# A change to a kernel

A Trainium2 kernel in Tile. Each change is traced through the code before it is run; then its result is given, and at the end why.

## The inputs

From the reference program:

~~~python
D_MODEL = 1024
BATCH = 1
SEQ = 2048
DEPTH = 1
G_GROUPS = 8
G_WIDTH = 512
G_HEAD = G_WIDTH // G_GROUPS
CHUNK = 128
R_WIDTH = 512
R_HEAD = 64
R_HEADS = R_WIDTH // R_HEAD
DECAY_LORA = 32
AAA_LORA = 32
GATE_LORA = 96
D_FF = 4 * D_MODEL
ALPHA = (2.0 * DEPTH) ** 0.25
BETA = (8.0 * DEPTH) ** -0.25
LN_EPS = 1e-5
GN_EPS = 64e-5
R_SHIFT_COLS = 3 * R_WIDTH + DECAY_LORA + AAA_LORA + GATE_LORA
IN_COLS = 2 * G_WIDTH + R_SHIFT_COLS + 2 * D_MODEL
kernel_name = 'hybrid_gmlp_rwkv7_deepnorm_adaln'
_first_inputs = setup_inputs
~~~

The reference program's inputs, by name, type and shape:

~~~text
x: float32 [1, 2048, 1024]
c: float32 [1, 1024]
w_ada: float32 [1, 1024, 6144]
b_ada: float32 [1, 6144]
w_in: float32 [1, 1024, 4768]
b_in: float32 [1, 4768]
g_ln_v: float32 [1, 512]
b_ln_v: float32 [1, 512]
w_spatial: float32 [1, 8, 128, 128]
b_spatial: float32 [1, 8, 128]
mu_shift: float32 [1, 1696]
w0: float32 [1, 512]
w_decay_up: float32 [1, 32, 512]
a0: float32 [1, 512]
w_aaa_up: float32 [1, 32, 512]
w_gate_up: float32 [1, 96, 512]
k_k: float32 [1, 512]
k_a: float32 [1, 512]
r_k: float32 [1, 8, 64]
gn_gain: float32 [1, 512]
gn_bias: float32 [1, 512]
w_branch_a: float32 [1, 512, 1024]
w_branch_b: float32 [1, 512, 1024]
w_out: float32 [1, 1024, 1024]
b_out: float32 [1, 1024]
ln1_g: float32 [1, 1024]
ln1_b: float32 [1, 1024]
w_ff1: float32 [1, 1024, 4096]
b_ff1: float32 [1, 4096]
w_ff2: float32 [1, 4096, 1024]
b_ff2: float32 [1, 1024]
ln2_g: float32 [1, 1024]
ln2_b: float32 [1, 1024]
~~~

## The kernel

This version passes the check below. Parts that the changes do not touch are left out, as marked.

~~~python
from contextlib import ExitStack
from itertools import chain
import concourse.bass as bass
import concourse.tile as tile
from concourse import mybir
from concourse.masks import make_identity
F32 = mybir.dt.float32
F32R = mybir.dt.float32r
AF = mybir.ActivationFunctionType
ALU = mybir.AluOpType
AX = mybir.AxisListType
PSUM = bass.MemoryType.PSUM
DRAM = bass.MemoryType.DRAM
P = 128
D = 1024
S = 2048
KT = D // P
TB = 512
NB = S // TB
HB = 128
C = 64
NC = HB // C
GW = 512
RW = 512
NP = 4
DFF = 4096
LN_EPS = 1e-5
GN_EPS = 64e-5
ALPHA = 2.0 ** 0.25
WB = 3
HC = 4
ORDERED = {mybir.EngineType.PE}
# ... lines 33 to 37 left out
Y_L = 6
Y_INV = 2.5
Y_T = 12
Y_C = 2
Y_G = 8
Y_A1 = 2
Y_A2 = 3
# ... lines 45 to 48 left out
Y_O = 1
Y_M = 8
# ... lines 51 to 53 left out
Y_ML = 1
Y_LN = 7
Y_H = 6
Y_Z2 = 7
Y_Z = 4
Y_T1 = 2
Y_L2 = 3
LA = 1
NF = 2
NL = 4
S_H = 'a'
S_H2 = 'v'
S_F = 'a'
KAPPA = 0.6065306597126334
FW = C + 96 + 6 * P
VCOLS = {}
# ... lines 70 to 79 left out
NV = _n
class Body:
    def __init__(self, tc, A, out, dbg=None, nblocks=NB):
        self.tc, self.nc, self.A, self.out = tc, tc.nc, A, out
        self.dbg = dbg or {}
        self.nblocks = nblocks
        with ExitStack() as ctx:
            self.ctx = ctx
            self.main()
    def pool(self, ctx, name, bufs=1, **kw):
        return ctx.enter_context(self.tc.tile_pool(name=name, bufs=bufs, **kw))
    def dump(self, key, ap):
        if key in self.dbg:
            self.nc.sync.dma_start(out=self.dbg[key], in_=ap)
    def main(self):
        nc, ctx = self.nc, self.ctx
        self.const = self.pool(ctx, "const")
        self.wp = self.pool(ctx, "wp")
        self.work = self.pool(ctx, "work")
        self.zp = self.pool(ctx, "zp")
        self.xp = self.pool(ctx, "xp")
        self.spill = {}
        self.ps = self.pool(ctx, "ps", space=PSUM)
        self.dr = self.pool(ctx, "dr", bufs=2, space=DRAM)
        with self.tc.manual_schedule(engines=ORDERED):
            self.run()
    def run(self):
# ... lines 107 to 112 left out
        right.close()
        self.rp = self.pool(self.right, "r0", side="right", reuse_waits="tile")
        def fill():
            yield from self.proj_rwkv(0)
            yield from self.uv(0)
            if nb > 1:
                yield from self.gates(0, then=lambda j: self.load_h_part(1, j))
                yield from self.proj_rwkv(1)
                yield from self.uv(1)
                yield from self.gates(1)
            else:
                yield from self.gates(0)
# ... lines 125 to 127 left out
        for b in range(nb):
# ... lines 129 to 143 left out
            if not last:
                self.rp = self.pool(self.right, f"r{b + 1}", side="right", reuse_waits="tile")
                bg = chain(self.rwkv(b + 1), self.merge_load(b + 1))
            if more:
# ... lines 148 to 170 left out
    def go(self, gen):
        for _ in gen:
            pass
    lat = 1.0
    def weave(self, gen, bg, drain=True):
        due = 0.0
        for _ in gen:
            due -= 1.0
            while due <= 0.0:
                w = next(bg, None)
                if w is None:
                    due = 1e9
                else:
                    due += w * self.lat
        if drain:
            self.go(bg)
    def vec(self, name, i=0, w=1):
        o, _ = VCOLS[name]
        return self.vecs[:, o + i:o + i + w]
    def setup(self):
        nc, A, const = self.nc, self.A, self.const
        self.vecs = const.tile([P, NV], F32, name="vecs")
        nc.sync.dma_start(out=self.vecs, in_=A["vecs"])
        self.ident = const.tile([P, P], F32, name="ident")
        make_identity(nc, self.ident)
        strict_incl = const.tile([P, 2, C], F32, name="mask_e")
        incl_strict = const.tile([P, 2, C], F32, name="mask_o")
# ... lines 198 to 206 left out
        self.scanmask = const.tile([P, HB], F32, name="scanmask")
        nc.vector.memset(self.scanmask, 1.0)
        nc.vector.memset(self.scanmask.rearrange("p (c t) -> p c t", t=C)[:, :, 0:1], 0.0)
        self.neghalf = const.tile([P, 32], F32, name="neghalf")
        nc.gpsimd.memset(self.neghalf, -0.5)
        self.unit0 = const.tile([P, 8, 32], F32, name="unit0")
# ... lines 213 to 218 left out
        self.ind = const.tile([P, 2], F32, name="ind")
# ... lines 220 to 222 left out
        self.hones = const.tile([P, P], F32, name="hones")
        nc.gpsimd.memset(self.hones, 0.0)
        for half in (0, 1):
            r = slice(half * C, half * C + C)
            nc.gpsimd.memset(self.hones[r, r], 1.0)
        self.hv = const.tile([P, 16 + 4 * 6], F32, name="hv")
# ... lines 229 to 232 left out
        nc.vector.tensor_scalar(hb[:, 24:28], self.vec("k_k", 0, 4), -1.0, None, op0=ALU.mult)
        nc.vector.tensor_scalar(hb[:, 28:32], self.vec("k_k", 0, 4), 0.5, None, op0=ALU.mult)
        nc.vector.tensor_scalar(hb[:, 32:36], self.vec("k_a", 0, 4), 0.5, None, op0=ALU.mult)
        nc.vector.tensor_scalar(hb[:, 36:40], self.vec("k_a", 0, 4), -0.5, 1.0, op0=ALU.mult, op1=ALU.add)
        self.b_gate_h, self.w0_h, self.a0_h = hb[:, 0:16], hb[:, 16:20], hb[:, 20:24]
        self.kk_n, self.kk_h, self.ka_h, self.ka_c = hb[:, 24:28], hb[:, 28:32], hb[:, 32:36], hb[:, 36:40]
        self.mix = const.tile([P, 2, 14], F32, name="mix")
# ... lines 240 to 243 left out
        self.carry = const.tile([P, 14], F32, name="carry")
        nc.vector.memset(self.carry, 0.0)
        self.Sc = [const.tile([P, NP, C], F32, name=f"Sc{i}") for i in range(2)]
# ... lines 247 to 249 left out
        self.mod = const.tile([P, 48], F32, name="mod")
        self.sc1p = const.tile([P, 8], F32, name="sc1p")
        self.first_tiles()
        self.lora = const.tile([P, 2, RW], F32R, name="lora")
        lr = self.sp.tile([P, 2, RW], F32, name="lraw", tag="lraw")
        for i in range(4):
            nc.sync.dma_start(out=lr[i * 32:i * 32 + 32], in_=A["lora"])
        nc.scalar.copy(out=self.lora, in_=lr)
        nc.vector.tensor_sub(lr[C:], lr[C:], self.lora[C:].bitcast(F32))
        nc.scalar.copy(out=self.lora[C:], in_=lr[C:])
        self.gup = const.tile([96, RW], F32, name="gup")
        nc.sync.dma_start(out=self.gup, in_=A["w_gate_up"])
    def spatial_bias(self, wsT, spB, ones):
        nc, A = self.nc, self.A
        rs = self.ps.tile([P, 4, P], F32, name="rs", tag="mm", bufs=4)
        for g in range(8):
            r = slice((g % 2) * C, (g % 2) * C + C)
            nc.tensor.matmul(rs[r, g // 2], lhsT=ones, rhs=wsT[:, g], start=True, stop=True)
        for dt in range(4):
            nc.vector.scalar_tensor_tensor(spB[:, dt], rs[:, dt], self.vec("b_ln_v", dt), spB[:, dt],
                                           op0=ALU.mult, op1=ALU.add)
        self.spBd = self.dr.tile([P, 4, P], F32, name="spBd", tag="spBd", bufs=1)
        nc.gpsimd.dma_start(out=self.spBd, in_=spB)
    def first_tiles(self):
# ... lines 274 to 278 left out
        pss = [self.ps.tile([P, TB], F32, name=f"first{o}", tag="mm" if o % 2 else "rw", bufs=4) for o in range(8)]
        for k in range(KT):
            self.mods([k, 8 + k], sp, 8)
            nc.vector.tensor_scalar(self.sc1p[:, k:k + 1], self.mod[:, 8 + k:9 + k], 1.0, None, op0=ALU.add)
            if k % 2 == 0:
                xr = self.wp.tile([P, 2, TB], F32, name="xraw", tag="raw", bufs=3)
                nc.sync.dma_start(out=xr, in_=A["xT"][0, k // 2])
            raw = sp.tile([P, FW], F32, name="fraw", tag="fraw", bufs=3)
            nc.sync.dma_start(out=raw, in_=A["w_first"][k])
            wh, wl = (sp.tile([P, FW], F32R, name=f"first{x}", tag=f"first{x}", bufs=3) for x in "hl")
# ... lines 289 to 293 left out
    def setup2(self):
        nc, const = self.nc, self.const
        yield Y_M0
        for n in range(16, 16 + M1):
            self.mods([n])
            yield Y_M
        g = const.tile([P, 2, 8], F32, name="gvec")
        nc.vector.tensor_scalar(g[:, 0], self.mod[:, 16:24], 0.5, None, op0=ALU.mult)
        nc.vector.tensor_mul(g[:, 1], self.mod[:, 16:24], self.vec("b_out", 0, 8))
        self.gdram = self.dr.tile([2, KT, P], F32, name="gdram", tag="gdram", bufs=1)
        nc.sync.dma_start(out=self.gdram.rearrange("a k p -> p a k"), in_=g, allow_slow_non_contiguous=True)
    def setup3(self):
        nc, const = self.nc, self.const
# ... lines 307 to 309 left out
        sc2p = const.tile([P, 8], F32, name="sc2p")
        nc.vector.tensor_scalar(sc2p, self.mod[:, 32:40], 1.0, None, op0=ALU.add)
        f = const.tile([P, 4, 8], F32, name="lnf")
        nc.vector.tensor_mul(f[:, 0], sc2p, self.vec("ln1_g", 0, 8))
        nc.vector.tensor_mul(f[:, 1], sc2p, self.vec("ln1_b", 0, 8))
        nc.vector.tensor_add(f[:, 1], f[:, 1], self.mod[:, 24:32])
        nc.vector.tensor_scalar(f[:, 2], self.vec("ln1_g", 0, 8), ALPHA, None, op0=ALU.mult)
        nc.vector.tensor_mul(f[:, 3], self.mod[:, 40:48], self.vec("b_ff2", 0, 8))
        nc.vector.scalar_tensor_tensor(f[:, 3], self.vec("ln1_b", 0, 8), ALPHA, f[:, 3], op0=ALU.mult, op1=ALU.add)
        self.lnf = f
    def load_silu(self, pool):
        nc = self.nc
        self.siluB = pool.tile([P, D], F32, name="siluB")
        nc.sync.dma_start(out=self.siluB, in_=self.A["c"].partition_broadcast(P))
        t = self.wp.tile([P, D], F32, name="sig", tag="raw", bufs=3)
        nc.scalar.activation(t, self.siluB, AF.Tanh, scale=0.5)
        nc.vector.scalar_tensor_tensor(self.siluB, t, 1.0, self.siluB, op0=ALU.add, op1=ALU.mult)
    def load_ws(self, wsT):
        nc = self.nc
        nc.sync.dma_start(out=wsT, in_=self.A["wsT"])
        nc.gpsimd.affine_select(out=wsT, in_=wsT, pattern=[[0, 8], [1, P]], base=0,
                                channel_multiplier=-1, compare_op=ALU.is_ge, fill=0.0)
    def mods(self, tiles, pool=None, bufs=3):
        nc = self.nc
        for n in tiles:
            w = (pool or self.wp).tile([P, D], F32, name="wada", tag="raw", bufs=bufs)
            nc.sync.dma_start(out=w, in_=self.A["w_ada"][n])
            nc.vector.scalar_tensor_tensor(w, w, 0.5, self.siluB, op0=ALU.mult, op1=ALU.mult,
                                           accum_out=self.mod[:, n:n + 1])
            nc.vector.tensor_add(self.mod[:, n:n + 1], self.mod[:, n:n + 1], self.vec("b_ada", n))
    def split(self, src, hi, lo, eng=None):
        nc = self.nc
        if eng == "v":
            nc.vector.tensor_copy(out=hi, in_=src)
        else:
            nc.scalar.copy(out=hi, in_=src)
        nc.vector.tensor_sub(lo, src, hi.bitcast(F32))
    def order(self):
        A, nb = self.A, self.nblocks
        def proj(b):
            if b:
                yield A["w_xwa"], KT * C
                yield A["w_xg"], KT * 96
            for p in range(0 if b else 2, NP):
                for j in range(3):
                    yield A["w_rkv"][4 * j + p], D
        def uv():
            for name in ("w_v", "w_u"):
                for n in range(4):
                    yield A[name][n], D
        def gates():
            for n in range(16):
                yield A["w_gate"][n], D
# ... lines 363 to 365 left out
        for b in range(nb):
# ... lines 367 to 377 left out
            for q in range(nq):
                for n in range(max(NF, q * HC + (q > 0)), min((q + 1) * HC + 1, nq * HC)):
                    yield A["w_ff1"][n], D
                for _ in range(2 if b == nb - 1 and q == nq - 1 else 1):
                    for n in range(HC):
                        yield A["w_ff2"][q, n], D
    def weights(self, n=D):
        while len(self.ahead) <= LA:
            w = next(self.todo, None)
            if w is None:
                break
            self.ahead.append((w[1], self.fetch(*w)))
        m, w = self.ahead.pop(0)
        assert m == n
        return w
    def fetch(self, src, n=D, pool=None):
        raw = self.wp.tile([P, D], F32, name="wraw", tag="raw", bufs=3)
        self.nc.sync.dma_start(out=raw[:, :n], in_=src)
        hi, lo = [(pool or self.wp).tile([P, D], F32R, name=t, tag=t, bufs=2 if pool else WB) for t in ("whi", "wlo")]
        self.split(raw[:, :n], hi[:, :n], lo[:, :n])
        return hi, lo
    def mm3(self, ps, wh, wl, xh, xl, start, stop):
        nc = self.nc
        nc.tensor.matmul(ps, lhsT=wh, rhs=xh, start=start, stop=False)
        nc.tensor.matmul(ps, lhsT=wh, rhs=xl, start=False, stop=False)
        nc.tensor.matmul(ps, lhsT=wl, rhs=xh, start=False, stop=stop)
    def fm(self, xs, m=P, kt=KT, koff=0, each=None):
        hi, lo = self.weights(kt * m)
        ps = self.ps.tile([P, TB], F32, name="fm_ps", tag="mm", bufs=4)
        for k in range(kt):
            self.mm3(ps[:m], hi[:, k * m:(k + 1) * m], lo[:, k * m:(k + 1) * m],
                     xs[0][koff + k], xs[1][koff + k], k == 0, k == kt - 1)
            if k % 2:
                if each:
                    each(k // 2)
                yield
        return ps[:m]
    def rsqrt(self, out, var, eps, scale=1.0):
        nc = self.nc
        nc.vector.tensor_scalar(out, var, scale, eps, op0=ALU.mult, op1=ALU.add)
        nc.gpsimd.tensor_tensor(out=out, in0=out, in1=self.neghalf[:out.shape[0], :out.shape[1]], op=ALU.pow)
    def xtiles(self):
        return tuple([self.xp.tile([P, TB], F32R, name=f"x{n}{k}", tag=f"x{n}{k}") for k in range(KT)] for n in "hl")
    def load_h(self, b):
        for j in range(4):
            self.load_h_part(b, j)
            yield Y_H
    def load_h_part(self, b, j):
        nc = self.nc
        if j == 0:
            self.h_of, self.hT = b, ([], [])
        raw = self.wp.tile([P, 2, TB], F32, name="xraw", tag="raw", bufs=3)
        nc.sync.dma_start(out=raw, in_=self.A["xT"][b, j])
        for kk in range(2):
            k = 2 * j + kk
            for n, ts in zip("hl", self.hT):
                ts.append(self.xp.tile([P, TB], F32R, name=f"x{n}{k}", tag=f"x{n}{k}"))
            self.load_h_tile(raw[:, kk], k, self.hT[0][k], self.hT[1][k])
    def load_h_tile(self, x, k, hi, lo):
        t = self.work.tile([P, TB], F32, name="ht", tag="t2", bufs=3)
        self.nc.scalar.activation(t, x, AF.Identity, scale=self.sc1p[:, k:k + 1], bias=self.mod[:, k:k + 1])
        self.split(t, hi, lo, S_H)
    def shift_mix(self, ps, m, name, i, c, out):
        nc = self.nc
        mu, nm, nb = self.vec("mu_" + name, i)[:m], self.mix[:m, 0, c:c + 1], self.mix[:m, 1, c:c + 1]
        zr = self.work.tile([P, TB + 1], F32, name="zraw", tag="zraw", bufs=2)[:m]
        nc.gpsimd.tensor_copy(out=zr[:, 0:1], in_=self.carry[:m, c:c + 1])
        nc.scalar.activation(zr[:, 1:], ps, AF.Identity, bias=self.vec("b_" + name, i)[:m])
        nc.gpsimd.tensor_copy(out=self.carry[:m, c:c + 1], in_=zr[:, TB:TB + 1])
        nc.scalar.activation(out, ps, AF.Identity, scale=nm, bias=nb)
        nc.vector.scalar_tensor_tensor(out, zr[:, 0:TB], mu, out, op0=ALU.mult, op1=ALU.add)
    def proj_rwkv(self, b):
        nc, A = self.nc, self.A
        if self.h_of != b:
            self.go(self.load_h(b))
        xwa = self.work.tile([C, TB], F32, name="xwa", tag="t2", bufs=3)
        pp = self.pre[0] if b == 0 else (yield from self.fm(self.hT, m=C))
        self.shift_mix(pp, C, "xwa", 0, 12, xwa)
        nc.scalar.activation(xwa[0:32], xwa[0:32], AF.Tanh)
        xg = self.work.tile([96, TB], F32, name="xg", tag="t2", bufs=3)
        pp = self.pre[1] if b == 0 else (yield from self.fm(self.hT, m=96))
        self.shift_mix(pp, 96, "xg", 0, 13, xg)
        nc.scalar.activation(xg, xg, AF.Tanh, scale=0.5)
        nc.vector.tensor_scalar(xg, xg, 0.5, 0.5, op0=ALU.mult, op1=ALU.add)
        xd = self.dr.tile([TB // HB, 96, HB], F32, name="xd", tag="xd", bufs=2)
        xs = self.dr.tile([TB // HB, 2, C, HB], F32, name="xs", tag="xs", bufs=2)
        parts = [self.work.tile([C, TB], F32R, name=f"xwa{n}", tag="t2", bufs=3) for n in range(2)]
        self.split(xwa, *parts)
        for n in range(2):
            nc.sync.dma_start(out=xs[:, n].rearrange("h p t -> p h t"), in_=parts[n].bitcast(F32).rearrange("p (h t) -> p h t", t=HB))
        nc.sync.dma_start(out=xd.rearrange("h p t -> p h t"), in_=xg.rearrange("p (h t) -> p h t", t=HB))
        zd = [self.dr.tile([TB // HB, P, 3, HB], F32, name=f"zd{p}", tag=f"zd{p}", bufs=2) for p in range(NP)]
        self.spill["z", b] = (xd, xs, zd)
        for p in range(NP):
            for j in range(3):
                i = 4 * j + p
                t = self.work.tile([P, TB], F32, name="zmix", tag="t2", bufs=3)
                pp = self.pre[2 + 3 * p + j] if b == 0 and p < 2 else (yield from self.fm(self.hT))
                self.shift_mix(pp, P, "rkv", i, i, t)
                nc.sync.dma_start(out=zd[p][:, :, j].rearrange("h p t -> p h t"),
                                    in_=t.rearrange("p (h t) -> p h t", t=HB))
    def rwkv(self, b):
        self.spill["yb", b] = self.dr.tile([P, NP, TB], F32, name="ybd", tag="ybd", bufs=2)
        nh = TB // HB
        q = [{} for _ in range(nh)]
        self.lat = (LAT0, LAT1, LAT2, LAT3)[b]
# ... lines 484 to 492 left out
    def rwkv_a(self, b, h, q):
        nc, rp, ps = self.nc, self.rp, self.ps
        work = rp
        ts = slice(h * HB, h * HB + HB)
        E, O = slice(0, C), slice(C, P)
        half = (E, O)
        ch = lambda ap: ap.rearrange("p (c t) -> p c t", t=C)
        G = [rp.tile([P, NP, NC, P], F32, name=f"G{i}", tag=f"G{i}", bufs=2) for i in range(2)]
        AB = rp.tile([P, NP, NC, P], F32, name="AB", tag="AB", bufs=2)
        BK = rp.tile([P, NP, NC, P], F32, name="BK", tag="BK", bufs=2)
        PC = rp.tile([P, NC, NP], F32, name="PC", tag="PC", bufs=2)
        ksq = rp.tile([P, NP, HB], F32, name="ksq", tag="ksq", bufs=1)
        if b == h == 0:
            yield Y_Z
        xd, xs, zd = self.spill["z", b]
        xwa = rp.tile([P, 2, HB], F32R, name="xwa", tag="xwa", bufs=1)
        for i in range(4):
            nc.sync.dma_start(out=xwa[i * 32:i * 32 + 32].bitcast(F32),
                              in_=xs[h, i % 2].rearrange("(a p) t -> p a t", a=2))
        xg = rp.tile([96, HB], F32, name="xg", tag="xg", bufs=2)
        nc.sync.dma_start(out=xg, in_=xd[h])
        zq = rp.tile([P, NP, 3, HB], F32, name="zq", tag="zq", bufs=2)
        if b or h:
            for p in range(NP):
                nc.sync.dma_start(out=zq[:, p], in_=zd[p][h])
        pst = lambda shape, name: ps.tile(shape, F32, name=name, tag="rw", bufs=4)
        ca, cr = (0, C), (C, 0)
        w1 = lambda name, bufs=1: rp.tile([P, HB], F32, name=name, tag=name, bufs=bufs)
        def first(p):
            fs = slice(p * P, p * P + P)
            if b == h == 0:
                nc.sync.dma_start(out=zq[:, p], in_=zd[p][h])
            zr, zk, zv = (zq[:, p, j] for j in range(3))
            ua = pst([P, 2, HB], "ua")
            for i in range(2):
                nc.tensor.matmul(ua[:, i], lhsT=self.lora[:, i, fs], rhs=xwa[:, i], start=True, stop=True)
            sg = w1("sg")
            nc.scalar.activation(sg, ua[:, 0], AF.Tanh, scale=0.5, bias=self.w0_h[:, p:p + 1])
            at = w1("at")
            nc.scalar.activation(at, ua[:, 1], AF.Tanh, scale=0.5, bias=self.a0_h[:, p:p + 1])
            nc.vector.tensor_scalar(sg, sg, 1.0, None, op0=ALU.add)
            cum = w1("cum")
            nc.vector.tensor_tensor_scan(cum, self.scanmask, sg, 0.0, op0=ALU.mult, op1=ALU.add)
            pt = rp.tile([P, NC, C + 1], F32, name="pt", tag="pt", bufs=2)
            nc.gpsimd.memset(pt[:, :, 0:1], 1.0)
            nc.scalar.activation(pt[:, :, 1:], ch(cum), AF.Exp, scale=-0.5 * KAPPA)
            pinv = w1("pinv")
            nc.scalar.activation(pinv, cum, AF.Exp, scale=0.5 * KAPPA)
            nc.gpsimd.tensor_copy(out=PC[:, :, p], in_=pt[:, :, C])
            kp = w1("kp", 2)
            nc.vector.tensor_scalar(kp, at, self.ka_h[:, p:p + 1], self.ka_c[:, p:p + 1], op0=ALU.mult, op1=ALU.add)
            nc.vector.tensor_mul(kp, kp, zk)
            t1 = w1("t1")
            nc.vector.scalar_tensor_tensor(t1, at, 1.0, pinv, op0=ALU.add, op1=ALU.mult)
            bk = rp.tile([P, NC, P], F32, name="bk", tag="bk", bufs=2)
            for i, r in enumerate(half):
                nc.vector.scalar_tensor_tensor(G[i][r, p, :, ca[i]:ca[i] + C], ch(zk)[r], self.kk_n[r, p:p + 1],
                                               pt[r, :, 0:C], op0=ALU.mult, op1=ALU.mult)
                nc.vector.tensor_mul(G[i][r, p, :, cr[i]:cr[i] + C], ch(zr)[r], pt[r, :, 1:])
                nc.vector.scalar_tensor_tensor(bk[r, :, ca[i]:ca[i] + C], ch(zk)[r], self.kk_h[r, p:p + 1],
                                               ch(t1)[r], op0=ALU.mult, op1=ALU.mult)
                nc.vector.tensor_mul(bk[r, :, cr[i]:cr[i] + C], ch(kp)[r], ch(pinv)[r])
            nc.scalar.activation(ksq[:, p], zk, AF.Square, scale=self.vec("k_k", p))
            nc.vector.scalar_tensor_tensor(kp, kp, self.vec("r_k", p), zr, op0=ALU.mult, op1=ALU.mult)
            return bk, kp
        def second(p, bk, kp):
            zr, zk, zv = (zq[:, p, j] for j in range(3))
            s0, s1 = pst([P, 3, P], "s0"), pst([P, 4, P], "s1")
            for c in range(NC):
                for i, sc in enumerate((s0, s1)):
                    nc.tensor.matmul(sc[:, c], lhsT=bk[half[i], c], rhs=G[i][half[i], p, c], start=True, stop=True)
            nc.tensor.matmul(s0[:, NC], lhsT=self.hones, rhs=kp, start=True, stop=True)
            for c in range(NC):
                nc.tensor.transpose(s1[:, NC + c], bk[:, c], self.ident)
            for i, sc in enumerate((s0, s1)):
                m = self.mask[i].rearrange("p a t -> p (a t)")[:, None, :].to_broadcast([P, NC, P])
                o = half[1 - i]
                nc.vector.tensor_mul(AB[half[i], p], sc[half[i], 0:NC], m[half[i]])
                nc.vector.tensor_mul(G[i][o, p], sc[o, 0:NC], m[o])
            nc.vector.tensor_mul(zk, s0[:, NC], zv)
            nc.scalar.copy(out=BK[:, p], in_=s1[:, NC:])
        pend = None
        for p in range(NP + 1):
            nxt = first(p) if p < NP else None
            yield Y_A1
            if pend:
                second(p - 1, *pend)
            pend = nxt
            yield Y_Z2 if b == h == 0 and 0 < p < NP - 1 else Y_A2
        ssp = pst([2, NP, HB], "ssp")
        nc.tensor.matmul(ssp, lhsT=self.ind, rhs=ksq, start=True, stop=True)
        ssq = work.tile([2, NP, HB], F32, name="ssq", tag="ssq", bufs=1)
        nc.scalar.copy(out=ssq, in_=ssp)
        U = NP * NC
        ld = self.dr.tile([4, U, 33, 32], F32, name="ld", tag="ld")
        for i in range(2):
            for f in range(2):
                fr = slice(f * 32, f * 32 + 32)
                nc.sync.dma_start(out=ld[2 * i + f, :, 32].rearrange("u t -> () u t"),
                                  in_=ssq[i:i + 1].rearrange("i p (c t) -> i (p c) t", t=C)[:, :, fr])
                nc.sync.dma_start(out=ld[2 * i + f, :, 0:32].rearrange("u s t -> s u t"),
                                  in_=AB[half[i]].rearrange("s p c t -> s (p c) t")[fr, :, ca[i] + f * 32:ca[i] + f * 32 + 32])
        q.update(ld=ld, G=G, AB=AB, BK=BK, PC=PC, zq=zq, xg=xg)
        yield Y_A3
    def rwkv_b(self, q):
        nc, rp, ps = self.nc, self.rp, self.ps
        work = rp
        pst = lambda shape, name: ps.tile(shape, F32, name=name, tag="rw", bufs=4)
        ca = (0, C)
        ld, AB = q["ld"], q["AB"]
        U = NP * NC
        L = work.tile([P, 33, 32], F32, name="L", tag="L", bufs=1)
# ... lines 605 to 607 left out
        L = L[:, 0:32]
# ... lines 609 to 613 left out
        T = work.tile([P, 8, 32], F32, name="T", tag="T", bufs=1)
        nc.vector.tensor_mul(T, self.unit0, rn[:, None, :].to_broadcast([P, 8, 32]))
        for t in range(1, 32):
            n, w = (t - 1) // 4 + 1, (t + 1 if t % 4 else t)
            tmp = work.tile([P, 8, 32], F32, name="tmp", tag="tmp", bufs=1)
            nc.vector.tensor_mul(tmp[:, :n, :w], T[:, :n, :w], L[:, :w, t][:, None, :].to_broadcast([P, n, w]))
            nc.vector.tensor_reduce(T[:, :n, t:t + 1], tmp[:, :n, :w], axis=AX.X, op=ALU.add)
            if t % 4 == 3:
                yield Y_INV
        td = self.dr.tile([4 * U, 32, 32], F32, name="td", tag="td")
        nc.sync.dma_start(out=td.rearrange("n (i q) t -> q n i t", q=4), in_=T)
        U16 = U
        TT = rp.tile([P, U16, C], F32, name="TT", tag="TT", bufs=2)
        for i in range(2):
            for f in range(2):
                r = slice(i * C + f * 32, i * C + f * 32 + 32)
                n = (2 * i + f) * U
                nc.sync.dma_start(out=TT[r, :, f * 32:f * 32 + 32], in_=td[n:n + U].rearrange("u j t -> j u t"))
            nc.gpsimd.memset(TT[i * C + 32:i * C + C, :, 0:32], 0.0)
        yield Y_T
        T11 = rp.tile([P, U16, 32], F32, name="T11", tag="tmp", bufs=1)
        zps = pst([P, U16, 32], "zps")
        Zs = rp.tile([P, U16, 32], F32, name="Zs", tag="T", bufs=1)
        tps = pst([P, U16, 32], "tps")
        qd = [(slice(i * C, i * C + 32), slice(i * C + 32, i * C + C)) for i in range(2)]
        for i, (lo, hi) in enumerate(qd):
            nc.vector.transpose(out=T11[lo].rearrange("p u t -> p (u t)"), in_=TT[lo, :, 0:32])
        yield Y_V1
        for u in range(U16):
            for i, (lo, hi) in enumerate(qd):
                nc.tensor.matmul(zps[hi, u], lhsT=AB[lo, u // NC, u % NC, ca[i] + 32:ca[i] + 64], rhs=T11[lo, u],
                                 start=True, stop=True)
        for i, (lo, hi) in enumerate(qd):
            (nc.scalar.copy if i else nc.vector.tensor_copy)(out=Zs[hi], in_=zps[hi])
        yield Y_V2
        for u in range(U16):
            for i, (lo, hi) in enumerate(qd):
                nc.tensor.matmul(tps[lo, u], lhsT=Zs[hi, u], rhs=TT[hi, u, 32:64], start=True, stop=True)
        for i, (lo, hi) in enumerate(qd):
            (nc.scalar.copy if i else nc.vector.tensor_copy)(out=TT[lo, :, 32:64], in_=tps[lo])
        q["TT"] = TT
        yield Y_V3
    def rwkv_c(self, b, h, q):
        nc, rp, ps = self.nc, self.rp, self.ps
        work = rp
        pst = lambda shape, name: ps.tile(shape, F32, name=name, tag="rw", bufs=4)
        ts = slice(h * HB, h * HB + HB)
        E, O = slice(0, C), slice(C, P)
        half = (E, O)
        cr = (C, 0)
        ybd = self.spill["yb", b]
        G, AB, BK, PC, zq, xg, TT = (q[k] for k in ("G", "AB", "BK", "PC", "zq", "xg", "TT"))
        vt = pst([P, NP, 2, C], "vt")
        for p in range(NP):
            nc.tensor.transpose(vt[:, p], zq[:, p, 2], self.ident)
        Qs = [rp.tile([P, 2, NP, C], F32, name="Q", tag="Q", bufs=2) for c in range(NC)]
        for c in range(NC):
            nc.scalar.copy(out=Qs[c][O, 0], in_=vt[half[c], :, 0])
            nc.vector.tensor_copy(out=Qs[c][E, 1], in_=vt[half[c], :, 1])
        Yt = rp.tile([P, NP, 2, C], F32, name="Yt", tag="Yt")
        for c in range(NC):
            Q, Sc = Qs[c], self.Sc[self.scur]
            for i in range(2):
                if c == 0:
                    nc.vector.tensor_copy(out=Q[half[i], i], in_=Sc[half[i]])
                else:
                    nc.vector.tensor_mul(Q[half[i], i], St[half[i]],
                                         PC[half[i], c - 1][:, :, None].to_broadcast([C, NP, C]))
            yield Y_C
            xy = pst([P, NP, C], "xy")
            us = pst([P, 2, NP, C], "us")
            for p in range(NP):
                for i in range(2):
                    nc.tensor.matmul(us[half[i], 1, p], lhsT=G[i][:, p, c, half[i]], rhs=Q[:, i, p], start=True, stop=True)
            Xs = rp.tile([P, NP, C], F32, name="Xs", tag="Xs", bufs=1)
            nc.vector.tensor_copy(out=Xs, in_=us[:, 1])
            for p in range(NP):
                for i in range(2):
                    nc.tensor.matmul(xy[half[1 - i], p], lhsT=G[i][:, p, c, half[1 - i]], rhs=Q[:, i, p], start=p == 0,
                                     stop=False, skip_group_check=True)
            yield Y_C
            for p in range(NP):
                for i in range(2):
                    r = half[i]
                    nc.tensor.matmul(us[r, 0, p], lhsT=TT[r, p * NC + c], rhs=Xs[r, p], start=True, stop=True)
            nc.vector.tensor_copy(out=Q[E, 0], in_=us[E, 0])
            nc.scalar.copy(out=Q[O, 1], in_=us[O, 0])
            yield Y_C
            for p in range(NP):
                for i in range(2):
                    nc.tensor.matmul(us[half[i], 1, p], lhsT=BK[:, p, c, half[i]], rhs=Q[:, i, p], start=True, stop=True)
            St = rp.tile([P, NP, C], F32, name="St", tag="St", bufs=2)
            nc.vector.tensor_add(St, us[:, 1], Sc)
            self.scur ^= 1
            for p in range(NP):
                for i in range(2):
                    nc.tensor.matmul(xy[half[1 - i], p], lhsT=AB[half[i], p, c, cr[i]:cr[i] + C], rhs=Q[half[i], i, p],
                                     start=False, stop=True, skip_group_check=True)
            nc.vector.tensor_mul(self.Sc[self.scur], St, PC[:, c][:, :, None].to_broadcast([P, NP, C]))
            nc.scalar.copy(out=Yt[half[c], :, 0], in_=xy[O])
            nc.vector.tensor_copy(out=Yt[half[c], :, 1], in_=xy[E])
        yv = Yt.rearrange("p k h i -> p (k h) i")
        st = work.tile([P, 2, NC * NP], F32, name="gnst", tag="gnst", bufs=1)
        sq = rp.tile([P, NC * NP, C], F32, name="gsq", tag="gsq", bufs=1)
        nc.vector.tensor_reduce(st[:, 0], yv, axis=AX.X, op=ALU.add)
        nc.vector.tensor_scalar(st[:, 0], st[:, 0], 1.0 / C, None, op0=ALU.mult)
        nc.vector.tensor_sub(yv, yv, st[:, 0][:, :, None].to_broadcast([P, NC * NP, C]))
        nc.scalar.activation(sq, yv, AF.Square)
        nc.vector.tensor_reduce(st[:, 1], sq, axis=AX.X, op=ALU.add)
        self.rsqrt(st[:, 1], st[:, 1], GN_EPS, 1.0 / C)
        nc.vector.tensor_mul(yv, yv, st[:, 1][:, :, None].to_broadcast([P, NC * NP, C]))
        yield Y_G
        yb = rp.tile([P, NP, HB], F32, name="yb", tag="yb")
        for p in range(NP):
            yp = pst([P, 2, HB], "yp")
            nc.tensor.transpose(yp[:, 0], Yt[:, p], self.ident)
            nc.tensor.matmul(yp[:, 1], lhsT=self.gup[:, p * P:p * P + P], rhs=xg, start=True, stop=True)
            y1 = rp.tile([P, HB], F32, name="y1", tag="t1", bufs=1)
            nc.scalar.activation(y1, yp[:, 0], AF.Identity, scale=self.vec("gn_gain", p), bias=self.vec("gn_bias", p))
            nc.vector.tensor_add(y1, y1, zq[:, p, 1])
            nc.vector.tensor_mul(yb[:, p], yp[:, 1], y1)
            yield Y_O
        nc.sync.dma_start(out=ybd[:, :, ts], in_=yb)
    def uv(self, b):
        nc, A, work, ps = self.nc, self.A, self.work, self.ps
        hi, lo = self.hT
        sd = self.dr.tile([P, 4, TB], F32, name="sd", tag="sd", bufs=2)
        ud = self.dr.tile([P, 4, TB], F32, name="ud", tag="ud", bufs=2)
        self.spill["ya", b] = (sd, ud)
        with ExitStack() as c:
            vp = self.pool(c, f"v{b}", reuse_waits="tile")
            wsT = vp.tile([P, 8, P], F32, name="wsT")
            self.load_ws(wsT)
            spB = vp.tile([P, 4, P], F32, name="spB")
            if b:
                nc.sync.dma_start(out=spB, in_=self.spBd)
            else:
                ones = vp.tile([P, C], F32, name="ones")
# ... lines 752 to 755 left out
            bvB = vp.tile([P, GW], F32, name="bvB")
            nc.sync.dma_start(out=bvB, in_=A["b_v"].partition_broadcast(P))
            vps = [ps.tile([P, TB], F32, name=f"vps{t}", tag="mm", bufs=4) for t in range(4)]
            for j in range(4):
                wh, wl = self.weights()
                for t in range(4):
                    tk = slice(t * P, t * P + P)
                    for kk in range(2):
                        k, w = 2 * j + kk, slice(kk * TB, kk * TB + TB)
                        self.mm3(vps[t], hi[k][:, tk], lo[k][:, tk], wh[:, w], wl[:, w], k == 0, k == KT - 1)
                    yield
            vs = []
            for t in range(4):
                v = vp.tile([P, GW], F32, name=f"v{t}")
                nc.vector.tensor_add(v, vps[t], bvB)
                vs.append(v)
            for v in vs:
                nc.scalar.activation(v, v, AF.Gelu_apprx_tanh)
                st = work.tile([P, 6], F32, name="vst", tag="vst", bufs=2)
                mv = work.tile([P, 2], F32, name="vmv", tag="vmv", bufs=2)
# ... lines 776 to 781 left out
            for n in range(4):
                pu = yield from self.fm(self.hT)
                u = work.tile([P, TB], F32, name="u", tag="t2", bufs=3)
                nc.scalar.activation(u, pu, AF.Gelu_apprx_tanh, bias=self.vec("b_u", n))
                nc.sync.dma_start(out=ud[:, n], in_=u)
            for t, v in enumerate(vs):
                sp = ps.tile([P, 4, P], F32, name="sp", tag="mm", bufs=4)
                for g in range(8):
                    r = slice((g % 2) * C, (g % 2) * C + C)
                    nc.tensor.matmul(sp[r, g // 2], lhsT=v[:, g * C:g * C + C], rhs=wsT[:, g], start=True, stop=True)
                sv = work.tile([P, 4, P], F32, name="sv", tag="t2", bufs=3)
                for dt in range(4):
                    nc.vector.scalar_tensor_tensor(sv[:, dt], sp[:, dt], self.vec("g_ln_v", dt),
                                                   spB[:, dt], op0=ALU.mult, op1=ALU.add)
                nc.sync.dma_start(out=sd[:, :, t * P:t * P + P], in_=sv)
                yield
    def gates(self, b, then=None):
        nc, A, work = self.nc, self.A, self.work
        gd = self.spill["g", b] = self.dr.tile([16, P, TB], F32, name="gd", tag="gd", bufs=2)
        hT = self.hT
        for n in range(16):
            pg = yield from self.fm(hT, each=then if n == 15 else None)
            g = work.tile([P, TB], F32, name="g", tag="t2", bufs=3)
            nc.scalar.activation(g, pg, AF.Tanh, scale=0.5, bias=self.b_gate_h[:, n:n + 1])
            nc.sync.dma_start(out=gd[n], in_=g)
    def merge_load(self, b):
        nc, work = self.nc, self.work
# ... lines 809 to 811 left out
        two = lambda name: tuple([bp.tile([P, TB], F32R, name=f"{name}{n}{k}", tag=f"{name}{n}{k}") for k in range(KT)] for n in "hl")
        self.y, self.merged = two("y"), two("m")
        for k in range(8):
            y = work.tile([P, TB], F32, name="yld", tag="t2", bufs=3)
            if k < 4:
                sd, ud = self.spill["ya", b]
                u = work.tile([P, TB], F32, name="uld", tag="t2", bufs=3)
# ... lines 819 to 825 left out
    def merge(self, b):
# ... lines 827 to 829 left out
        for n in range(8):
            pa = yield from self.fm(self.y, kt=4)
            pb = yield from self.fm(self.y, kt=4, koff=4)
            ga = bp.tile([P, 2, TB], F32, name="ga", tag="ga", bufs=2)
            nc.sync.dma_start(out=ga[:, 0], in_=gd[n])
            nc.sync.dma_start(out=ga[:, 1], in_=gd[8 + n])
            nc.vector.scalar_tensor_tensor(ga[:, 0], ga[:, 0], 1.0, pa, op0=ALU.add, op1=ALU.mult)
            nc.vector.scalar_tensor_tensor(ga[:, 1], ga[:, 1], 1.0, pb, op0=ALU.add, op1=ALU.mult)
            nc.vector.tensor_add(ga[:, 0], ga[:, 0], ga[:, 1])
            self.split(ga[:, 0], mh[n], ml[n])
    def out_proj(self, b):
        nc, A, work, ps, bp = self.nc, self.A, self.work, self.ps, self.mp
# ... lines 842 to 844 left out
        zr = self.z1 = self.zp.tile([P, KT, TB], F32, name="zr", tag="zr")
        zt = zr.rearrange("p k (t f) -> p t k f", f=P)
        st = [work.tile([P, 2, 6], F32, name=f"lst{t}", tag="lst", bufs=4) for t in range(4)]
        for nh in range(2):
            ns = slice(nh * TB, nh * TB + TB)
            gB = [bp.tile([P, TB], F32, name=f"gB{i}", tag=f"yl{2 * nh + i}") for i in range(2)]
            for i in range(2):
                nc.sync.dma_start(out=gB[i], in_=self.gdram[i].rearrange("k p -> (k p)")[ns].partition_broadcast(P))
            ops = [ps.tile([P, TB], F32, name=f"ops{t}", tag="rw" if nh else "mm", bufs=4) for t in range(4)]
            f3 = lambda ap: ap.rearrange("p (k f) -> p k f", f=P)
            xs = []
            def skip(t):
                x = bp.tile([P, TB], F32, name="xt", tag=f"yh{4 * nh + t}")
                nc.sync.dma_start(out=x, in_=A["x"][b * TB + t * P:b * TB + t * P + P, ns])
                nc.vector.scalar_tensor_tensor(x, x, ALPHA, gB[1], op0=ALU.mult, op1=ALU.add)
                xs.append(x)
            def add(j, t, wh, wl):
                tk = slice(t * P, t * P + P)
                for kk in range(2):
                    k, w = 2 * j + kk, slice(kk * TB, kk * TB + TB)
                    self.mm3(ops[t], mh[k][:, tk], ml[k][:, tk], wh[:, w], wl[:, w], k == 0, k == KT - 1)
            def rows(t):
                z = zt[:, t, 4 * nh:4 * nh + 4]
                nc.vector.tensor_mul(z, f3(ops[t]), f3(gB[0]))
                nc.vector.tensor_add(z, z, f3(xs[t]))
                nc.vector.bn_stats(st[t][:, nh], z)
                if nh:
                    mv = work.tile([P, 2], F32, name="lmv", tag="lmv", bufs=2)
                    nc.vector.bn_aggr(mv, st[t])
                    self.rsqrt(mv[:, 1:2], mv[:, 1:2], LN_EPS)
                    nc.vector.scalar_tensor_tensor(mv[:, 0:1], mv[:, 0:1], -1.0, mv[:, 1:2], op0=ALU.mult, op1=ALU.mult)
                    nc.scalar.activation(zt[:, t], zt[:, t], AF.Identity, scale=mv[:, 1:2], bias=mv[:, 0:1])
            if nh:
                ws = [self.fetch(A["w_out"][nh, j], pool=op) for j in range(2)] + [self.weights() for j in range(2)]
                for t in range(4):
                    skip(t)
                for t in range(4):
                    for j in range(4):
                        add(j, t, *ws[j])
                        yield
                    rows(t)
            else:
                for j in range(4):
                    w = self.weights()
                    skip(j)
                    for t in range(4):
                        add(j, t, *w)
                        yield
                for t in range(4):
                    rows(t)
        close.close()
    def second_input(self, zr, parts):
        nc, work, ps = self.nc, self.work, self.ps
# ... lines 898 to 900 left out
        self.pfs = [ps.tile([P, TB], F32, name=f"pf{n}", tag="rw", bufs=4) for n in range(NF)]
        def add(k, sl):
            ks = slice(k * P, k * P + P)
            for n in range(NF):
                self.mm3(self.pfs[n][:, sl], ws[n][0][:, ks], ws[n][1][:, ks], hi[k][:, sl], lo[k][:, sl],
                         k == 0, k == KT - 1)
        for t0, t1 in parts:
            sl = slice(t0 * P, t1 * P)
            for k in range(KT):
                tp = ps.tile([P, TB], F32, name="tp", tag="mm", bufs=4)[:, sl]
                for t in range(t0, t1):
                    nc.tensor.transpose(tp[:, (t - t0) * P:(t - t0 + 1) * P], zr[:, k, t * P:t * P + P], self.ident)
                h = work.tile([P, TB], F32, name="h2t", tag="t2", bufs=3)[:, sl]
                nc.scalar.activation(h, tp, AF.Identity, scale=f[:, 0, k:k + 1], bias=f[:, 1, k:k + 1])
                self.split(h, hi[k][:, sl], lo[k][:, sl], S_H2)
                nc.scalar.activation(zr[:, k, sl], tp, AF.Identity, scale=f[:, 2, k:k + 1], bias=f[:, 3, k:k + 1])
                if k >= NL:
                    add(k - NL, sl)
            for k in range(KT - NL, KT):
                add(k, sl)
        return hi, lo
    def ff(self, h2, res, last):
        nc, A, work, ps, fp = self.nc, self.A, self.work, self.ps, self.gp
        nq = DFF // P // HC
        hid = {}
        def first(n):
            pf = self.pfs[n] if n < NF else (yield from self.fm(h2))
            hh = fp.tile([P, TB], F32R, name="hh", tag="hh", bufs=HC + 1)
            hl = fp.tile([P, TB], F32R, name="hl", tag="hl", bufs=HC + 1)
            r = work.tile([P, TB], F32, name="r", tag="t2", bufs=3)
            nc.scalar.activation(r, pf, AF.Relu, bias=self.vec("b_ff1", n))
            nc.scalar.activation(r, r, AF.Square)
            self.split(r, hh, hl, S_F)
            hid[n] = (hh, hl)
# ... lines 935 to 942 left out
    def second(self, res, q, ts):
        G2 = 8 // HC
        w = ts.stop - ts.start
        for g in range(HC):
            wh, wl = self.weights()
            pfs = [self.ps.tile([P, TB], F32, name="ff2", tag="mm", bufs=4)[:, :w] for _ in range(G2)]
            order = [(i, k) for ks in (range(HC - 1), (HC - 1,)) for i in range(G2) for k in ks]
            for j, (i, k) in enumerate(order):
                o = (i * HC + k) * P
                hh, hl = self.hid[q * HC + k]
                self.mm3(pfs[i], wh[:, o:o + P], wl[:, o:o + P], hh[:, ts], hl[:, ts], k == 0, k == HC - 1)
                if j % 2 and (w == TB or j % 4 == 3):
                    yield
            for i in range(G2):
                n = g * G2 + i
                self.nc.vector.scalar_tensor_tensor(res[:, n, ts], pfs[i], self.mod[:, 40 + n:41 + n], res[:, n, ts],
                                                    op0=ALU.mult, op1=ALU.add)
    def ff_half(self, res, i):
        yield from self.second(res, DFF // P // HC - 1, slice(i * (TB // 2), (i + 1) * (TB // 2)))
    def ln2(self, b, res):
        nc, A, ps, fp, work = self.nc, self.A, self.ps, self.gp, self.work
# ... lines 964 to 966 left out
        for name in ("ln2_g", "ln2_b"):
            for i in range(2):
                w = fp.tile([P, TB], F32, name=f"lnB{i}", **({"tag": f"{name}{i}"} if last else {"tag": "hh", "bufs": HC + 1}))
                nc.sync.dma_start(out=w, in_=A[name][i * TB:i * TB + TB].partition_broadcast(P))
                lnB.append(w)
        for t in range(4):
            tps = []
            st = work.tile([P, 2, 6], F32, name="lst", tag="lst", bufs=4)
            mv = work.tile([P, 2], F32, name="lmv", tag="lmv", bufs=2)
            for i in range(2):
                tp = ps.tile([P, TB], F32, name="tq", tag="rw", bufs=4)
# ... lines 978 to 983 left out
            for i in range(2):
                y = fp.tile([P, TB], F32, name="y", **({"tag": "y", "bufs": 4} if last else {"tag": "hl", "bufs": HC + 1}))
# ... lines 986 to 995 left out
    def cols(w, m=P):
        kt = w.shape[0] // P
        return w.reshape(kt, P, w.shape[1] // m, m).transpose(2, 1, 0, 3).reshape(w.shape[1] // m, P, kt * m)
    def rows(w):
        return w.reshape(4, 2, P, w.shape[1]).transpose(0, 2, 1, 3).reshape(4, P, 2 * w.shape[1])
# ... lines 1001 to 1006 left out
    first = [w[:, 2560:2720]] + [w[:, c:c + P] for p in range(2) for c in range(1024 + p * P, 2560, RW)]
# ... lines 1008 to 1025 left out
    def put(name, v):
        o, n = VCOLS[name]
        if n == 1:
            vecs[:v.size, o] = v
        else:
            vecs[:, o:o + n] = v.reshape(n, P).T
# ... lines 1032 to 1045 left out
def kernel(**inputs):
# ... lines 1047 to 1051 left out
    A = {k: nc.dram_tensor(f"in_{k}_dram", v.shape, mybir.dt.from_np(v.dtype), kind="ExternalInput").ap()
         for k, v in arrays.items()}
    out = nc.dram_tensor("out_0_dram", (S, D), F32, kind="ExternalOutput").ap()
# ... lines 1055 to 1059 left out
~~~

## The check

Each version is built for the chip and then run in the instruction-level simulator with its race detector on. The run must end, and the outputs must be finite and agree with the reference within bounds. A version can fail by a data race, a semaphore race, a deadlock, NaN or inf, wrong values, a read of memory that it has not written, or a refusal by the build. The simulator fills memory that was never written with NaN and refuses most reads of bytes that still belong to an earlier tile. Tile gives a tile its slot at its first write; tiles of one tag take their slots in the order in which the code first writes them, while other ready work may be reordered; a deadlock over slots is found when the kernel is built.

## Change 1, to the kernel above

~~~diff
--- before.py
+++ after.py
@@ -501,7 +501,6 @@
         AB = rp.tile([P, NP, NC, P], F32, name="AB", tag="AB", bufs=2)
         BK = rp.tile([P, NP, NC, P], F32, name="BK", tag="BK", bufs=2)
         PC = rp.tile([P, NC, NP], F32, name="PC", tag="PC", bufs=2)
-        ksq = rp.tile([P, NP, HB], F32, name="ksq", tag="ksq", bufs=1)
         if b == h == 0:
             yield Y_Z
         xd, xs, zd = self.spill["z", b]
@@ -518,19 +517,29 @@
         pst = lambda shape, name: ps.tile(shape, F32, name=name, tag="rw", bufs=4)
         ca, cr = (0, C), (C, 0)
         w1 = lambda name, bufs=1: rp.tile([P, HB], F32, name=name, tag=name, bufs=bufs)
+        if b == h == 0:
+            for p in range(NP):
+                nc.sync.dma_start(out=zq[:, p], in_=zd[p][h])
+        uas = [pst([P, 2, 2, HB], "ua") for _ in range(NP // 2)]
+        for p in range(NP):
+            for i in range(2):
+                nc.tensor.matmul(uas[p // 2][:, p % 2, i], lhsT=self.lora[:, i, p * P:p * P + P], rhs=xwa[:, i],
+                                 start=True, stop=True)
+        sgs = rp.tile([P, NP, HB], F32, name="sg", tag="sg", bufs=1)
+        ats = rp.tile([P, NP, HB], F32, name="at", tag="at", bufs=1)
+        for p in range(NP):
+            ua = uas[p // 2][:, p % 2]
+            nc.scalar.activation(sgs[:, p], ua[:, 0], AF.Tanh, scale=0.5, bias=self.w0_h[:, p:p + 1])
+            nc.scalar.activation(ats[:, p], ua[:, 1], AF.Tanh, scale=0.5, bias=self.a0_h[:, p:p + 1])
+        nc.vector.tensor_scalar(sgs, sgs, 1.0, None, op0=ALU.add)
+        yield Y_A1
+        ksqs = {}
         def first(p):
-            fs = slice(p * P, p * P + P)
-            if b == h == 0:
-                nc.sync.dma_start(out=zq[:, p], in_=zd[p][h])
             zr, zk, zv = (zq[:, p, j] for j in range(3))
-            ua = pst([P, 2, HB], "ua")
-            for i in range(2):
-                nc.tensor.matmul(ua[:, i], lhsT=self.lora[:, i, fs], rhs=xwa[:, i], start=True, stop=True)
-            sg = w1("sg")
-            nc.scalar.activation(sg, ua[:, 0], AF.Tanh, scale=0.5, bias=self.w0_h[:, p:p + 1])
-            at = w1("at")
-            nc.scalar.activation(at, ua[:, 1], AF.Tanh, scale=0.5, bias=self.a0_h[:, p:p + 1])
-            nc.vector.tensor_scalar(sg, sg, 1.0, None, op0=ALU.add)
+            sg, at = sgs[:, p], ats[:, p]
+            if p % 2 == 0:
+                ksqs[p] = ksqs[p + 1] = rp.tile([P, 2, HB], F32, name="ksq", tag="ksq", bufs=1)
+            ksq = ksqs[p]
             cum = w1("cum")
             nc.vector.tensor_tensor_scan(cum, self.scanmask, sg, 0.0, op0=ALU.mult, op1=ALU.add)
             pt = rp.tile([P, NC, C + 1], F32, name="pt", tag="pt", bufs=2)
@@ -552,18 +561,27 @@
                 nc.vector.scalar_tensor_tensor(bk[r, :, ca[i]:ca[i] + C], ch(zk)[r], self.kk_h[r, p:p + 1],
                                                ch(t1)[r], op0=ALU.mult, op1=ALU.mult)
                 nc.vector.tensor_mul(bk[r, :, cr[i]:cr[i] + C], ch(kp)[r], ch(pinv)[r])
-            nc.scalar.activation(ksq[:, p], zk, AF.Square, scale=self.vec("k_k", p))
+            nc.scalar.activation(ksq[:, p % 2], zk, AF.Square, scale=self.vec("k_k", p))
             nc.vector.scalar_tensor_tensor(kp, kp, self.vec("r_k", p), zr, op0=ALU.mult, op1=ALU.mult)
             return bk, kp
-        def second(p, bk, kp):
+        def second(ps_, made):
+            sc = {p: (pst([P, 4, P], "s0"), pst([P, 4, P], "s1")) for p in ps_}
+            for p in ps_:
+                for c in range(NC):
+                    for i in range(2):
+                        nc.tensor.matmul(sc[p][i][:, c], lhsT=made[p][0][half[i], c], rhs=G[i][half[i], p, c],
+                                         start=True, stop=True)
+            for p in ps_:
+                bk, kp = made[p]
+                s0, s1 = sc[p]
+                nc.tensor.matmul(s0[:, NC], lhsT=self.hones, rhs=kp, start=True, stop=True)
+                for c in range(NC):
+                    nc.tensor.transpose(s1[:, NC + c], bk[:, c], self.ident)
+            for p in ps_:
+                nc.tensor.matmul(sc[p][0][0:2, NC + 1], lhsT=self.ind, rhs=ksqs[p][:, p % 2], start=True, stop=True)
+            return sc
+        def third(p, s0, s1):
             zr, zk, zv = (zq[:, p, j] for j in range(3))
-            s0, s1 = pst([P, 3, P], "s0"), pst([P, 4, P], "s1")
-            for c in range(NC):
-                for i, sc in enumerate((s0, s1)):
-                    nc.tensor.matmul(sc[:, c], lhsT=bk[half[i], c], rhs=G[i][half[i], p, c], start=True, stop=True)
-            nc.tensor.matmul(s0[:, NC], lhsT=self.hones, rhs=kp, start=True, stop=True)
-            for c in range(NC):
-                nc.tensor.transpose(s1[:, NC + c], bk[:, c], self.ident)
             for i, sc in enumerate((s0, s1)):
                 m = self.mask[i].rearrange("p a t -> p (a t)")[:, None, :].to_broadcast([P, NC, P])
                 o = half[1 - i]
@@ -571,18 +589,17 @@
                 nc.vector.tensor_mul(G[i][o, p], sc[o, 0:NC], m[o])
             nc.vector.tensor_mul(zk, s0[:, NC], zv)
             nc.scalar.copy(out=BK[:, p], in_=s1[:, NC:])
-        pend = None
-        for p in range(NP + 1):
-            nxt = first(p) if p < NP else None
-            yield Y_A1
-            if pend:
-                second(p - 1, *pend)
-            pend = nxt
-            yield Y_Z2 if b == h == 0 and 0 < p < NP - 1 else Y_A2
-        ssp = pst([2, NP, HB], "ssp")
-        nc.tensor.matmul(ssp, lhsT=self.ind, rhs=ksq, start=True, stop=True)
-        ssq = work.tile([2, NP, HB], F32, name="ssq", tag="ssq", bufs=1)
-        nc.scalar.copy(out=ssq, in_=ssp)
+            nc.scalar.copy(out=ssq[:, p], in_=s0[0:2, NC + 1])
+        ssq = work.tile([2, NP, HB], F32, name="ssq", tag="gsq", bufs=1)
+        made = {}
+        for p0 in range(0, NP, 2):
+            for p in (p0, p0 + 1):
+                made[p] = first(p)
+                yield Y_A1 + Y_A2
+            sc = second((p0, p0 + 1), made)
+            for p in (p0, p0 + 1):
+                third(p, *sc[p])
+            yield Y_A2
         U = NP * NC
         ld = self.dr.tile([4, U, 33, 32], F32, name="ld", tag="ld")
         for i in range(2):
@@ -724,10 +741,13 @@
         nc.vector.tensor_mul(yv, yv, st[:, 1][:, :, None].to_broadcast([P, NC * NP, C]))
         yield Y_G
         yb = rp.tile([P, NP, HB], F32, name="yb", tag="yb")
+        yps = [pst([P, 2, 2, HB], "yp") for _ in range(NP // 2)]
         for p in range(NP):
-            yp = pst([P, 2, HB], "yp")
-            nc.tensor.transpose(yp[:, 0], Yt[:, p], self.ident)
-            nc.tensor.matmul(yp[:, 1], lhsT=self.gup[:, p * P:p * P + P], rhs=xg, start=True, stop=True)
+            nc.tensor.transpose(yps[p // 2][:, p % 2, 0], Yt[:, p], self.ident)
+        for p in range(NP):
+            nc.tensor.matmul(yps[p // 2][:, p % 2, 1], lhsT=self.gup[:, p * P:p * P + P], rhs=xg, start=True, stop=True)
+        for p in range(NP):
+            yp = yps[p // 2][:, p % 2]
             y1 = rp.tile([P, HB], F32, name="y1", tag="t1", bufs=1)
             nc.scalar.activation(y1, yp[:, 0], AF.Identity, scale=self.vec("gn_gain", p), bias=self.vec("gn_bias", p))
             nc.vector.tensor_add(y1, y1, zq[:, p, 1])
~~~

### Trace

1. Hunks, in order.
 - Head of `rwkv_a`: the `ksq` tile `[P, NP, HB]` goes.
 - Middle: the `zq[:, p]` loads for `b == h == 0` move out of `first(p)` into one loop ahead of all compute. `uas` makes two "rw" banks of `[P, 2, 2, HB]`, and `sgs`/`ats` replace the one-pair `sg`/`at`. One `yield Y_A1` follows, and `ksq` becomes a pair tile, tag "ksq", bufs 1.
 - `second` takes two pairs and four "rw" banks, `s0` grows to `[P, 4, P]`, and the `ind` product goes into `s0[0:2, NC + 1]`. `third` holds the evacuations.
 - Loop: the pairwise order replaces the `pend` pipeline. `ssq` moves to tag "gsq", and its copy goes into `third`.
 - `rwkv_c`: two `yps` banks replace four `yp` tiles.

2. PSUM shapes. `[P, 2, 2, HB]` F32 is 2·2·128·4 = 2048 B, one bank, and `[P, 4, P]` is also 2048 B. `s0` columns: `NC` = 2, so blocks 0 and 1 hold scores, block 2 the `hones` product, and block 3 rows 0 and 1 the `ind` product. All fit.

3. Does a later `start=True` in one bank damage earlier results? The Trainium skill's PSUM page says that the first matmul of a group clears bits, not data, over the bank and the written quadrants. No group here is continued after another starts: each product is one matmul with `start=True, stop=True`, or a transpose. The `ind` product is M = 2 at partition 0 and touches quadrant 0 only. Nothing accumulates later, so the data stand.

4. Operands. `ind` is `[P, 2]` F32 and `ksqs[p][:, p % 2]` is `[P, 128]` F32, so the output is `[2, 128]`. `nc.scalar.copy(out=ssq[:, p], in_=s0[0:2, NC + 1])` starts at partition 0 on both sides, and ScalarE may read PSUM. The four copies fill all of `ssq` before the `ld` DMA reads it.

5. Single-buffer rotations. `ksq` for p = 2 reuses the slot of pair (0, 1). Its last reader is the `ind` matmul in `second((0, 1))`, which the code emits before `first(2)`, so no cycle. `kp` and `bk` have bufs 2 and two live tiles; their last readers are in `second`, before `first(2)` and `first(3)`. `cum`, `pinv` and `t1` are consumed inside `first`. `ksqs[p]` is set at even p for p and p + 1, so both names exist.

6. Space. `sg` and `at` grow by 1536 B each, 3072 in all. `ksq` shrinks from 2048 to 1024, and the "ssq" tag of 2048 goes: −3072. "gsq" holds 2·4·64·4 = 2048 B and `ssq` `[2, 4, 128]` takes 2048 B. The net change is zero.

7. Is the shared "gsq" slot, or the four-bank `second`, a cycle? `ssq` stays live from `third(0)` through the second pair to the `ld` DMAs. If the normalisation of another `rwkv_c` came between, `gsq` would wait for that release while ordered PE put `yps` ahead of `second((2, 3))`. Likewise `second` writes four "rw" banks with no yield, while `rwkv_c` holds `xy` and `us` across yields. Both need the steps of `rwkv_a` and `rwkv_c` to be interleaved. The scheduling in `rwkv` is left out, so this remains a possible deadlock, not a shown one.

8. `yps`: two banks are filled by four transposes and four matmuls, then read pair by pair. Every writer precedes its reader in the code, and the slots free after the reads. Closed.

9. The moved load. Who writes `zd[p][0]` before `nc.sync.dma_start(out=zq[:, p], in_=zd[p][h])`? `proj_rwkv(0)` writes it, in its final loop. For p = 0 and 1, `pp = self.pre[2 + 3 * p + j] if b == 0 and p < 2`, so there is no yield and all six writes precede the first yield of `fill`. For p = 2 and 3 each of three projections goes through `self.fm`, which yields at every odd k: 4 yields, so 12 per pair. The last write of `zd[2]` therefore comes after about 12 yields, and that of `zd[3]` after about 24.

10. The old timing, taking `lat` = 1. `rwkv_a` yields `Y_Z` = 4 and loads pair 0. After 2 + 3 more it loads pair 1 near step 9. After 2 + `Y_Z2` = 7 it loads pair 2 near 18, past 12. After another 9 it loads pair 3 near 27, past 24. The expression `Y_Z2 if b == h == 0 and 0 < p < NP - 1` existed for exactly this.

11. The new timing. After the same `Y_Z` = 4 the loop loads p = 0, 1, 2 and 3 with no yield between. In `weave` the first `rwkv` step follows the first step of `fill`; `due` becomes 3, and the next call comes about four steps later. Then `proj_rwkv(0)` has made about 5 yields: `zd[2]` has only its j = 0 write, and `zd[3]` has none. The `zq[:, 2]` load reads j = 1 and 2 unwritten, and the `zq[:, 3]` load reads a tile with no earlier write at all.

12. Can Tile repair that order? Its dependencies come from accesses already traced. A write issued later in the code than the read becomes a write-after-read, so the read goes first. The weave call in `run` and `LAT0` are left out. For the hoisted load to be late enough, `LAT0` would need to be about 6, or `rwkv(0)` would have to start after `proj_rwkv(0)`. In either case `Y_Z` and `Y_Z2` would have no purpose, so the printed lines speak against it.

13. Could a harmless value arrive? `zq[:, 3]` feeds `zr`, `zk` and `zv`, hence `G`, `bk` and `ksq` of pair 3. Unwritten DRAM is NaN-filled and would spread, but the offending access itself is the DMA read, which precedes any arithmetic.

14. Weighing. The hoisted read of `zd[2]` and `zd[3]` ahead of their writers follows from the emission order and does not depend on engine timing. The slot cycles of step 7 rest on unseen interleaving and rank second, though the build would report them earlier. NaN downstream ranks third, as a consequence of the first. The forecast is a failure through reading memory that was not yet written.

Verdict before the run: it reads memory that it has not written, or goes out of bounds (chance of passing: 6 in 100).

### Result

The version produced NaN or inf.

~~~text
NonfiniteError: zd3_568 has 49152 nan elements, 100%
~~~

## Trying a fix

Steps 9 and 11 found it: the hoisted load reads `zd[3][0]` before `proj_rwkv(0)` writes it. The message's `zd3` is that tile; 49152 = 128·3·128 is its whole chunk, hence 100%. The loads must return to `first(p)`, with `Y_Z2` pacing pairs 2 and 3.

~~~diff
--- before.py
+++ after.py
@@ -518,7 +518,4 @@
         ca, cr = (0, C), (C, 0)
         w1 = lambda name, bufs=1: rp.tile([P, HB], F32, name=name, tag=name, bufs=bufs)
-        if b == h == 0:
-            for p in range(NP):
-                nc.sync.dma_start(out=zq[:, p], in_=zd[p][h])
         uas = [pst([P, 2, 2, HB], "ua") for _ in range(NP // 2)]
         for p in range(NP):
@@ -537,4 +534,6 @@
         def first(p):
             zr, zk, zv = (zq[:, p, j] for j in range(3))
+            if b == h == 0:
+                nc.sync.dma_start(out=zq[:, p], in_=zd[p][h])
             sg, at = sgs[:, p], ats[:, p]
             if p % 2 == 0:
@@ -596,5 +595,5 @@
             for p in (p0, p0 + 1):
                 made[p] = first(p)
-                yield Y_A1 + Y_A2
+                yield Y_A1 + (Y_Z2 if b == h == 0 and 0 < p < NP - 1 else Y_A2)
             sc = second((p0, p0 + 1), made)
             for p in (p0, p0 + 1):
~~~

The summed yields before the four loads become 6, 11, 23 and 32, against 4, 9, 18 and 27 in the passing kernel, so each load follows its writers under the same `LAT0`. The failed version got past the build, which speaks against the slot cycle of step 7. The remaining risk is that the first chunk's total yield shifts later interleaving in the left-out scheduling, or that the NaN hid another fault. Chance of passing: 86 in 100.

The patched version passed the check.

The run confirms that the order is cured; the patched version was not run on a chip. The grouped matmuls and evacuations stay; the hoist of the first chunk's loads is given up. "must return to `first(p)`" is too strong: a loop placed late enough would also do. The longer yields were not tested alone: without them the loads fall at 6, 11, 19 and 24. Pair 2 would then still load later than at the passing kernel's 18, so "with `Y_Z2` pacing pairs 2 and 3" is too strong for it. Pair 3 would load before the passing kernel's 27, and whether that is too early depends on `LAT0` and the weave call, which are left out.

## Why change 1 failed

Tile orders an access only against those already traced, so a write emitted after the read is placed behind it, never before it. The NaN fill comes from the check's rules. In the passing kernel the per-pair loads, spread over the yields of `rwkv_a`, let `proj_rwkv(0)` emit its writes first.

A run on the chip would be wrong too: the DMA would fetch whatever DRAM held, corrupting pair 3 from the first `HB` = 128 tokens on (not run).

The trace in hindsight. The forecast was right about the failure and its cause, but not about the class: the check reported NaN or inf, which step 14 ranked third, because unwritten memory is filled with NaN and the NaN was found in `zd3` itself. Steps 9 and 12 decided it.

Taking `lat` = 1, as step 10 does, step 11 miscounts; with the left-out `LAT0` the count may differ. With `lat` = 1, "about four steps later" is three: `due` = 3 reaches 0 at the fourth `fill` step. "about 5 yields" is then 4. "`zd[2]` has only its j = 0 write" would be false at that count: `fm` yields at k = 7 before returning, so nothing of pair 2 would be written. The message names only `zd3`, which does not show whether `zd[2]` was complete.

Step 7's slot doubts are settled for the build and this check: the patched version keeps `ssq` on "gsq" and the four-bank `second`, and passes. Steps 10 to 12 rest on `LAT0` and the weave call, which are left out.

To carry over. When a load moves earlier in a generator woven with the generator that writes its source, count the yields of both up to each load and its last write, because Tile orders only against writes already emitted.
